# A change to a kernel

A Trainium2 kernel in raw Bass. Each change is traced through the code before it is run; then its result is given, and at the end why.

## The inputs

From the reference program:

~~~python
D_MODEL = 1024
BATCH = 1
SEQ = 512
DEPTH = 1
DEC_BATCH = 8
DEC_SEQ = 4
PAST_LEN = 256
PAGE_SIZE = 128
D_RNN = D_MODEL
RNN_BLOCKS = 16
RNN_BLOCK_W = D_RNN // RNN_BLOCKS
CONV_W = 4
LRU_C = 8.0
N_HEADS = 8
HEAD_DIM = 64
ATT_W = N_HEADS * HEAD_DIM
IDX_HEADS = 8
IDX_DIM = 64
TOPK_MAX = 256
QBLOCK = 128
N_BUCKETS = 32
MAX_DISTANCE = 128
D_FF = ((-(-8 * D_MODEL // 3) + 255) // 256) * 256
P_DIM = 256
EPS = 1e-6
IN_WIDTHS = (D_RNN, D_RNN, ATT_W, ATT_W, ATT_W, IDX_HEADS * IDX_DIM, IDX_DIM, IDX_HEADS, D_MODEL, D_MODEL)
D_IN = sum(IN_WIDTHS)
kernel_name = 'hybrid_rglru_dsa_decoder_step'
~~~

The reference program's inputs, by name, type and shape:

~~~text
x_prompt: float32 [1, 512, 1024]
x_sample: float32 [8, 4, 1024]
p_prompt: float32 [1, 1, 512, 256]
p_sample: float32 [1, 8, 4, 256]
cache_k: float32 [1, 20, 128, 8, 64]
cache_v: float32 [1, 20, 128, 8, 64]
cache_idx_k: float32 [1, 20, 128, 64]
state_rglru_h: float32 [1, 8, 1024]
state_conv: float32 [1, 8, 3, 1024]
page_table: int32 [8, 2]
rel_bias: float32 [32, 8]
norm_mix: float32 [1, 1024]
w_in: float32 [1, 1024, 6216]
conv_w: float32 [1, 4, 1024]
conv_b: float32 [1, 1024]
w_rg_a: float32 [1, 16, 64, 64]
b_rg_a: float32 [1, 1024]
w_rg_x: float32 [1, 16, 64, 64]
b_rg_x: float32 [1, 1024]
lru_lambda: float32 [1, 1024]
w_rnn_out: float32 [1, 1024, 1024]
w_att_out: float32 [1, 512, 1024]
w_o: float32 [1, 1024, 1024]
norm_ffn: float32 [1, 1024]
w_ffn_gate: float32 [1, 1024, 2816]
w_ffn_up: float32 [1, 1024, 2816]
w_ffn_down: float32 [1, 2816, 1024]
norm_ple: float32 [1, 1024]
w_ple_gate: float32 [1, 1024, 1024]
w_ple_proj: float32 [1, 256, 1024]
norm_final: float32 [1024]
~~~

## The kernel

This version passes the check below. Parts that the changes do not touch are left out, as marked.

~~~python
from contextlib import ExitStack
import numpy as np
import concourse.bass as bass
from concourse import mybir
F32 = mybir.dt.float32
F32R = mybir.dt.float32r
I32 = mybir.dt.int32
ALU = mybir.AluOpType
ACT = mybir.ActivationFunctionType
P = 128
D = 1024
DC = D // P
SEQ = 512
NB = 8
NJ = 4
NS = NB * NJ
T = SEQ + NS
HT = T // 2
TT = SEQ // P
NH = 8
HD = 64
ATT = NH * HD
HP = NH // 2
PG = 128
NPG = 2
PAST = NPG * PG
# ... lines 27 to 34 left out
LW = 640
# ... lines 36 to 41 left out
RING = 4
# ... lines 43 to 52 left out
NR = 44
# ... lines 54 to 57 left out
    def w_in(kind, j, cols=P):
        return (kind, j, [("w_in", 0, DC, W_AT[kind] + P * j, cols, "h", 0)])
    def square(kind, j, weight, operand, chunks=DC):
        return (kind, j, [(weight, 0, chunks, P * j, P, operand, 0)])
    tiles = [w_in("iq", j) for j in range(HP)] + [w_in("ik", 0, HD + NH)]
    for kind in ("q", "k", "v"):
        tiles += [w_in(kind, j) for j in range(HP)]
    tiles.append(w_in("xr", 0))
    for c in range(DC):
        tiles += [w_in("xr", c + 1)] * (c + 1 < DC) + [w_in("gr", c)]
# ... lines 68 to 72 left out
    tiles += [square("pp", j, "w_ple_proj", "p", PD // P) for j in range(DC)]
    for f0, fn in FFN_HALVES:
        for f in range(f0, f0 + fn):
            tiles += [square("gate", f, "w_ffn_gate", "h"), square("up", f, "w_ffn_up", "h")]
# ... lines 77 to 82 left out
TILES = plan_tiles()
UNITS = [(t, k, u) for t, (_, _, us) in enumerate(TILES) for k, u in enumerate(us)]
FIRST = {}
# ... lines 86 to 92 left out
    NTH[(_k, _j, _k == "down" and _u[0][1] >= FA)] = _t
LAST_UNIT = {t: n for n, (t, _, _) in enumerate(UNITS)}
# ... lines 95 to 107 stand in the diff
            jobs += ["spt", "spn"]
    for s in range(STEPS):
        jobs.append(("qk", s))
        if s == 3:
            jobs += ["st_a", "st_b"]
# ... lines 113 to 126 left out
def hybrid_decoder_step(nc, a, o):
# ... lines 128 to 130 left out
    def place(name, shape, dt=F32, over=None, plus=0):
        size = 4 * int(np.prod(shape[1:]))
        if over is None:
            spot[name] = free[0]
            free[0] += (size + 31) // 32 * 32
        else:
            spot[name] = spot[over] + plus
        assert spot[name] + size <= 229344, (name, spot[name] + size - 229344)
        return nc.alloc_sbuf_tensor_at(name, shape, dt, offset=spot[name])
# ... lines 140 to 142 left out
    h_hi = place("h_hi", [P, DC, T], F32R)
    h_lo = place("h_lo", [P, DC, T], F32R)
# ... lines 145 to 148 left out
    kT = place("kT", [P, HP, T])
# ... lines 150 to 158 left out
    prmT = place("prmT", [P, DC, NR])
# ... lines 160 to 162 left out
    stat = place("stat", [P, 64])
    sstat = place("sstat", [P, 8])
    top8 = place("top8", [P, 8])
# ... lines 166 to 171 stand in the diff
    idxp = place("idxp", [P, NB * NPG, 2, HD], F32, "act_lo")
    iks = place("iks", [P, NB, PAST], F32, "act_lo", 8192)
    prm = place("prm", [NR, D], F32, "act_lo", 17408)
# ... lines 175 to 186 left out
    vT = place("vT", [P, HP, T], F32, "x")
    ktok = [place(f"ktok{i}", [P, ATT], F32, "act_lo", 2048 * i) for i in range(2)]
    kpg = [place(f"kpg{i}", [P, NPG, ATT], F32, "act_hi", 17408 + 4096 * i) for i in range(2)]
    kts = [place(f"kts{i}", [P, HP, PAST], F32, "act_lo", 17920 + 4096 * i) for i in range(2)]
# ... lines 191 to 215 left out
    pp = place("pp", [P, DC, T], F32, "qT")
    sqacc = place("sqacc", [P, T], F32, "iqT")
    sqt = [place(f"sqt{i}", [P, T], F32, "iqT", 2176 * (1 + i)) for i in range(2)]
    rb = place("rb", [P, T], F32, "iqT", 2176 * 3)
    ytok = place("ytok", [P, TT + 1, D], F32, "h_hi")
    psD = nc.alloc_psum_tensor("psD", [P, 4, 512], F32)
    psX = [nc.alloc_psum_tensor(f"psX{i}", [P, 512], F32)[:] for i in range(4)]
    lines_d = nc.dram_tensor("bias_lines", [NH, P, LW], F32, kind="Internal").ap()
    x_d = nc.dram_tensor("x_saved", [P, DC * T], F32, kind="Internal").ap()
    ctx = ExitStack()
    with ctx:
# ... lines 227 to 230 left out
        w_loaded = sems("w_loaded", RING)
# ... lines 232 to 237 left out
        ik_dup, lines_saved, x_saved = sem("ik_dup"), sem("lines_saved"), sem("x_kept")
# ... lines 239 to 241 left out
        sq_done, rstd_v, rstd_a, diag_ok = sem("sq_done"), sem("rstd_v"), sem("rstd_a"), sem("diag_ok")
        n_t, n_hi, n_lo_v, n_lo_p = sem("n_t"), sem("n_hi"), sem("n_lo_v"), sem("n_lo_p")
        xn_ok, sq_ok, sqacc_ok, rb_v, rb_a = sem("xn_ok"), sem("sq_ok"), sem("sqacc_ok"), sem("rb_v"), sem("rb_a")
# ... lines 245 to 265 left out
        def bank(job):
            return psX[AUX[job] % 2]
        def got_tile(eng, t):
            eng.wait_ge(w_used, LAST_UNIT[t] + 1)
        def got_job(eng, job):
            eng.wait_ge(aux_done, AUX[job] + 1)
        def read_job(ins, job):
            return ins.then_inc(aux_read[AUX[job] % 2], 1)
        def read_tile(ins, t):
            return ins.then_inc(tile_read[t % 2], 1)
        def job_read(eng, job):
            n = AUX[job]
            eng.wait_ge(aux_read[n % 2], n // 2 + 1)
        def tile_is_read(eng, kind, j, last=False):
            t = NTH[(kind, j, last)]
            eng.wait_ge(tile_read[t % 2], t // 2 + 1)
        def all_read(eng, kind, n):
            tile_is_read(eng, kind, n - 2)
            tile_is_read(eng, kind, n - 1)
# ... lines 285 to 291 left out
        U = {k: FIRST[(k, 0)] for k in ("iq", "ik", "q", "k", "v", "xr", "ga", "gb", "wo", "pp", "pg")}
# ... lines 293 to 295 left out
        def _(sp):
            def load(n):
                if n >= len(UNITS):
                    return
                _, _, (w, r0, rc, c0, cc, _, _) = UNITS[n]
                if n >= RING:
                    sp.wait_ge(w_lo, n - RING + 1)
                src = a[w][0, P * r0:P * (r0 + rc), c0:c0 + cc].rearrange("(c p) n -> p c n", p=P)
                sp.dma_start(wraw[:, n % RING, 0:rc, 0:cc], src).then_inc(w_loaded[n % RING], 16)
            def pages(dst, pool, b, got):
                for g in range(NPG):
                    page = sp.value_load(pt[0:1, NPG * b + g:NPG * b + g + 1], min_val=0, max_val=n_pool - 1)
                    src = a[pool][0, bass.ds(page, 1)].rearrange("o s h d -> (o s) (h d)")
                    sp.dma_start(dst[:, g, :], src).then_inc(got, 16)
# ... lines 310 to 312 left out
            for row, name in ((R_MIX, "norm_mix"), (R_FFN, "norm_ffn"), (R_PLE, "norm_ple"), (R_CB, "conv_b"),
                              (R_BA, "b_rg_a"), (R_BX, "b_rg_x"), (R_LAM, "lru_lambda")):
                sp.dma_start(prm[row:row + 1, :], a[name]).then_inc(prm_in, 16)
            sp.dma_start(prm[R_FIN:R_FIN + 1, :], a["norm_final"].rearrange("(o d) -> o d", o=1)).then_inc(prm_in, 16)
            sp.dma_start(prm[R_CW:R_CW + CW, :], a["conv_w"][0]).then_inc(prm_in, 16)
            sp.dma_start(prm[R_SC:R_SH, :], a["state_conv"][0].rearrange("b i d -> (b i) d")).then_inc(prm_in, 16)
            sp.dma_start(prm[R_SH:NR, :], a["state_rglru_h"][0]).then_inc(prm_in, 16)
# ... lines 320 to 325 left out
            for b in range(NB):
                for g in range(NPG):
                    page = sp.value_load(pt[0:1, NPG * b + g:NPG * b + g + 1], min_val=0, max_val=n_pool - 1)
                    src = a["cache_idx_k"][0, bass.ds(page, 1)].rearrange("o s d -> (o s) d")
                    for r in range(2):
                        sp.dma_start(idxp[:, NPG * b + g, r, :], src).then_inc(idxp_in, 16)
# ... lines 332 to 341 stand in the diff
            load(8)
            job_read(sp, "ik")
# ... lines 344 to 367 left out
            for t in range(TT + 1):
                load(17 + t)
                rows = P if t < TT else NS
                job_read(sp, ("kout", t))
                dst = (o["k_prompt"][0, 0, P * t:P * (t + 1)].rearrange("s h d -> s (h d)") if t < TT
                       else o["k_sample"][0].rearrange("b j h d -> (b j) (h d)"))
                sp.dma_start(dst, ktok[t % 2][0:rows, :]).then_inc(ktok_out[t % 2], 16)
# ... lines 375 to 382 stand in the diff
            for t in range(TT + 1):
                job_read(sp, ("vout", t))
                dst = (o["v_prompt"][0, 0, P * t:P * (t + 1)].rearrange("s h d -> s (h d)") if t < TT
                       else o["v_sample"][0].rearrange("b j h d -> (b j) (h d)"))
                sp.dma_start(dst, vtok[:, t, :] if t < TT else vtok_s[:]).then_inc(out_done, 16)
# ... lines 388 to 397 left out
            for h in range(NH):
                if h >= 2:
                    sp.wait_ge(tm_ok, TT * (h - 1))
                src = bass.AP(tensor=lines_d.tensor, offset=LW * P * h + P - 1, ap=[[LW - 1, P], [1, SEQ]])
                sp.dma_start(th[h % 2][:], src).then_inc(th_in[h % 2], 16)
# ... lines 403 to 428 left out
            for t in range(TT + 1):
# ... lines 430 to 432 left out
                dst = (o["y_prompt"][0, P * t:P * (t + 1), :] if t < TT
                       else o["y_sample"].rearrange("b j d -> (b j) d"))
                sp.dma_start(dst, ytok[0:rows, t, :]).then_inc(out_done, 16)
# ... lines 436 to 438 left out
            sp.wait_ge(x_saved, 16)
        @block.scalar
        def _(act):
# ... lines 442 to 447 left out
            def round_weights(n):
                if n >= len(UNITS):
                    return
                _, _, (_, _, rc, _, cc, _, _) = UNITS[n]
                act.wait_ge(w_loaded[n % RING], 16 * (n // RING + 1))
                if n >= RING:
                    act.wait_ge(w_used, n - RING + 1)
                sc.copy(whi[:, n % RING, 0:rc, 0:cc], wraw[:, n % RING, 0:rc, 0:cc]).then_inc(w_hi, 1)
            def norm_hi(k, c):
# ... lines 457 to 463 stand in the diff
                rows = P if t < TT else NS
                act.wait_ge(x_in[t], 16)
# ... lines 466 to 468 left out
                    act.wait_ge(pool_const, 1)
                sc.activation(junk[0:rows, :], xtok[0:rows, t, :], ACT.Square,
# ... lines 471 to 495 stand in the diff
                act.wait_ge(diag_ok, 2)
# ... lines 497 to 502 stand in the diff
            read_tile(sc.copy(two(ik2[0:HD, :]), acc(t)[0:HD]), t)
            round_weights(n + RING)
            n += 1
            def index_relu(s):
                got_job(act, ("idx", s))
# ... lines 508 to 512 left out
            def key_rows(t):
                rows = P if t < TT else NS
                got_job(act, ("kout", t))
                if t >= 2:
                    act.wait_ge(ktok_out[t % 2], 16 * (t // 2))
                else:
                    job_read(act, ("iks", 3))
                    job_read(act, ("iks", 2))
                read_job(sc.copy(ktok[t % 2][0:rows, :], bank(("kout", t))[0:rows, :]), ("kout", t))
            def value_rows(t):
                rows = P if t < TT else NS
                got_job(act, ("vout", t))
                dst = vtok[:, t, :] if t < TT else vtok_s[:]
                read_job(sc.copy(dst, bank(("vout", t))[0:rows, :]), ("vout", t))
            def past_keys(b):
                for g in range(NPG):
                    got_job(act, ("kts", b, g))
                    if b >= 2 and g == 0:
                        act.wait_ge(slogit_b, b - 1)
                    dst = kts[b % 2][:, :, PG * g:PG * (g + 1)]
                    src = bank(("kts", b, g))[:].rearrange("p (m s) -> p m s", s=PG)
                    read_job(sc.copy(dst, src), ("kts", b, g))
            for kind, dst, scale in (("q", qT, HD ** -0.5), ("k", kT, 1.0), ("v", vT, 1.0)):
                for t in tiles_of(kind):
                    j = TILES[t][1]
# ... lines 538 to 559 stand in the diff
                sc.activation(ps_s[:, g, :], ps_s[:, g, :], ACT.Exp, bias=sstat[:, g:g + 1], scale=-1.0,
                              accum_out=sstat[:, 2 + g:3 + g]).then_inc(sexp_ok, 1)
            def sample_turned():
                got_job(act, "spt")
                read_job(sc.copy(pts[:].rearrange("p a g q -> p (a g q)"), bank("spt")), "spt")
                got_job(act, "spn")
                read_job(sc.copy(ptn[:].rearrange("p g q -> p (g q)"), bank("spn")[0:NS, 0:2 * P]), "spn")
            def sample_out_hi():
                act.wait_ge(spv_b, NB)
                for h in range(2):
                    src = psX[2][HD * h:HD * (h + 1), 0:HP * 64].rearrange("p (m b h j) -> p m b h j", m=HP, b=NB, h=2)
                    for m in range(HP):
                        sc.copy(act_hi[HD * h:HD * (h + 1), 8 + m, SEQ:T].rearrange("p (b j) -> p b j", j=NJ),
                                src[:, m, :, h, :]).then_inc(so_hi, 1)
            def conv_line(c, t):
# ... lines 575 to 582 left out
                sc.copy(seqs(xe[s][:, S0:EXT])[:, :, 0:CW - 1],
                        prmT[:, c, R_SC:R_SH].rearrange("p (b i) -> p b i", b=NB)).then_inc(xe_ok, 1)
                sc.copy(xe[s][:, CW - 1:CW - 1 + HT], ps[:, 0, :]).then_inc(xe_ok, 1)
                sc.copy(xe[s][:, CW - 1 + HT:S0], ps[:, 1, 0:SEQ - HT]).then_inc(xe_ok, 1)
# ... lines 587 to 589 left out
                tile_is_read(act, "xr", c)
                if c >= 2:
                    act.wait_ge(u_ok, c - 1)
                sc.activation(xc[s][:], xe[s][:, 0:EO], ACT.Identity, scale=prmT[:, c, R_CW:R_CW + 1],
                              bias=prmT[:, c, R_CB:R_CB + 1]).then_inc(tap0, 1)
# ... lines 595 to 620 left out
            def y_upper(c):
                act.wait_ge(yt_ok, c + 1)
                sc.copy(act_hi[:, c, :], hmul[c % 2][:]).then_inc(y_hi, 1)
# ... lines 624 to 646 left out
            def attend_exp(s):
                w = P * (s % TT + 1)
                job_read(act, ("qk", s))
                sc.activation(pr[s % 3][:, 0:w], pr[s % 3][:, 0:w], ACT.Exp, bias=stat[:, 24 + s % 2:25 + s % 2],
                              scale=-1.0, accum_out=stat[:, 26 + s % 2:27 + s % 2]).then_inc(exp_ok, 1)
# ... lines 652 to 660 left out
            def attend_out_hi(m):
                act.wait_ge(pv_done, 2 * TT * (m + 1))
                sc.copy(act_hi[:, 8 + m, 0:SEQ], psX[3][:]).then_inc(o_hi, 1)
# ... lines 664 to 692 left out
            def upper(dst, k, hi_ok, scale=1.0):
                sc.activation(dst, hmul[k % 2][:], ACT.Copy, scale=scale).then_inc(hi_ok, 1)
            for j in range(DC):
# ... lines 696 to 704 left out
                if j >= 1 and j - 1 <= TT:
                    t = j - 1
                    c0, c1 = (P * t, P * (t + 1)) if t < TT else (SEQ, T)
# ... lines 708 to 718 left out
                sc.activation(sqt[i % 2][:], x[:, c, :], ACT.Square).then_inc(sq_ok, 1)
            for j in range(DC):
# ... lines 721 to 735 stand in the diff
                for f in range(fn):
# ... lines 737 to 756 left out
            act.wait_ge(rb_v, 2)
# ... lines 758 to 760 left out
            for j in range(DC):
# ... lines 762 to 768 left out
                if j >= 1:
                    square(2, j - 1)
                    sc.activation(pp[:, j - 1, :], x[:, j - 1, :], ACT.Copy,
                                  scale=prmT[:, j - 1, R_FIN:R_FIN + 1]).then_inc(xf_ok, 1)
            square(2, DC - 1)
            sc.activation(pp[:, DC - 1, :], x[:, DC - 1, :], ACT.Copy,
                          scale=prmT[:, DC - 1, R_FIN:R_FIN + 1]).then_inc(xf_ok, 1)
# ... lines 776 to 785 left out
        def _(dve):
# ... lines 787 to 792 left out
            def inverse_mean(ap, src):
# ... lines 794 to 843 stand in the diff
                w = LW // 2
                read_job(v.tensor_copy(lines[:, w * k:w * (k + 1)], bank(job)[0:NH, 0:w]), job)
            got_job(dve, "selT")
            read_job(v.tensor_copy(selT[:].rearrange("p g c -> p (g c)"), bank("selT")[:, 0:2 * NS]), "selT")
# ... lines 848 to 861 left out
            v.tensor_scalar(lru[:, 5, :], prmT[:, :, R_BX], 0.5, None, ALU.mult).then_inc(lru_v, 1)
            got_job(dve, "ik")
            kw = HD + NH
            src = bank("ik")[:, 0:(TT + 1) * kw].rearrange("p (t c) -> p t c", c=kw)
# ... lines 866 to 885 left out
            for g in range(2):
                src = bank("iwcol")[:, NH * g:NH * (g + 1)].unsqueeze(1).broadcast_to([P, NB // 2, NH])
# ... lines 888 to 918 left out
            dve.wait_ge(slogit_b, NB)
            dve.wait_ge(bias_in, 16 * 2 * NB // 2 * NJ)
# ... lines 921 to 936 left out
            def sample_out_lo():
                dve.wait_ge(so_hi, 2 * HP)
                for h in range(2):
                    rows = slice(HD * h, HD * (h + 1))
                    src = psX[2][rows, 0:HP * 64].rearrange("p (m b h j) -> p m b h j", m=HP, b=NB, h=2)
# ... lines 942 to 1052 left out
            for j in range(DC):
# ... lines 1054 to 1068 left out
                if j >= 1 and j - 1 <= TT:
                    tt = j - 1
                    c0, c1 = (P * tt, P * (tt + 1)) if tt < TT else (SEQ, T)
                    dve.wait_ge(p_hi_ok, tt + 1)
# ... lines 1073 to 1085 left out
            def row_factor(jobs):
# ... lines 1087 to 1091 left out
                v.reciprocal(rb[:], rb[:]).then_inc(rb_v, 1)
# ... lines 1093 to 1101 left out
            dve.wait_ge(rb_a, 1)
            norm(1, R_FFN, rb[:])
            k = 0
            for half, (f0, fn) in enumerate(FFN_HALVES):
                t0 = FIRST_TILE["gate"] + half * (2 * FA + DC)
                for f in range(fn):
                    t = t0 + 2 * f + 1
                    tile_is_read(dve, "gate", k)
# ... lines 1110 to 1113 left out
                    elif k == 1:
                        dve.wait_ge(n_lo_p, 8)
# ... lines 1116 to 1128 left out
            dve.wait_ge(rb_a, 2)
            norm(2, R_PLE, rb[:])
            for j in range(DC):
# ... lines 1132 to 1134 left out
                tile_is_read(dve, "pp", j)
                if j == 1:
                    dve.wait_ge(n_lo_p, 12)
# ... lines 1138 to 1152 left out
            inverse_mean(stat[:, 40:40 + TT + 1], stat[:, 40:40 + TT + 1]).then_inc(fs_v, 1)
# ... lines 1154 to 1161 left out
        def _(pool):
            g_ = nc.gpsimd
# ... lines 1164 to 1168 left out
            def lower_weights(n):
                if n >= len(UNITS):
                    return
                _, _, (_, _, rc, _, cc, _, _) = UNITS[n]
                s = n % RING
                pool.wait_ge(w_hi, n + 1)
                g_.tensor_tensor(wlo[:, s, 0:rc, 0:cc], wraw[:, s, 0:rc, 0:cc], whi[:, s, 0:rc, 0:cc].bitcast(F32),
# ... lines 1176 to 1182 stand in the diff
                if c == 0:
                    pool.wait_ge(ktok_out[0], 16 * 3)
                    pool.wait_ge(ktok_out[1], 16 * 2)
                if c == 5:
                    pool.wait_ge(spv_b, NB)
# ... lines 1188 to 1192 left out
            def own_new_keys(ap, fill):
# ... lines 1194 to 1196 left out
                return g_.affine_select(out=v, in_=v, compare_op=ALU.is_ge, fill=fill, base=NJ - 1,
                                        pattern=[[NJ, NB], [0, NJ]], channel_multiplier=-1)
            link(g_.memset(ident[:], 0.0))
            g_.affine_select(out=ident[:], in_=ident[:], compare_op=ALU.not_equal, fill=1.0, base=0,
                             pattern=[[-1, P]], channel_multiplier=1).then_inc(ident_ok, 1)
            g_.memset(stat[:], 1.0).then_inc(pool_const, 1)
# ... lines 1203 to 1213 stand in the diff
            v = sel[:].rearrange("p g (b h j) -> p (g b) h j", b=NB // 2, h=NH)
            link(g_.affine_select(out=v, in_=v, compare_op=ALU.not_equal, fill=1.0, base=0,
                                  pattern=[[-NJ, NB], [0, NH], [-1, NJ]], channel_multiplier=1))
            link(g_.memset(hm[:], 1.0))
            link(g_.affine_select(out=hm[:], in_=hm[:], compare_op=ALU.is_ge, fill=0.0, base=0,
                                  pattern=[[-NS, NB // 2], [-NJ, NH]], channel_multiplier=1))
# ... lines 1220 to 1226 stand in the diff
                    for h in range(2):
                        rows = slice(HD * h, HD * (h + 1))
                        dst = iqbd[rows].rearrange("p b (m h j) -> p b m h j", h=2, j=NJ)[:, :, :, h, :]
                        src = iqT[rows, :, SEQ:T].rearrange("p m (b j) -> p b m j", j=NJ)
                        for m in range(HP):
                            g_.tensor_copy(dst[:, :, m, :], src[:, :, m, :]).then_inc(iqbd_ok, 1)
                        pool.wait_ge(iqbd_ok, HP * (h + 1))
                if n == U["xr"]:
                    job_read(pool, ("vout", TT))
                    for s in range(2):
                        ins = g_.memset(xe[s][:, 0:CW - 1], 0.0)
                        if s:
# ... lines 1239 to 1246 stand in the diff
                        w = P * (i + 1)
                        if i == 0:
# ... lines 1249 to 1254 left out
                        g_.tensor_tensor(tm[s % 2][:, 0:w], th[h % 2][:, SEQ - w:SEQ], m[:], ALU.add).then_inc(tm_ok, 1)
# ... lines 1256 to 1266 left out
                if n == U["q"] + HP + 1:
# ... lines 1268 to 1271 left out
                    for h in range(2):
                        rows = slice(HD * h, HD * (h + 1))
                        for m in range(HP):
                            c0 = NJ * (2 * m + h)
# ... lines 1276 to 1279 left out
                    g_.memset(bd[:], 0.0).then_inc(bd_zero, 1)
# ... lines 1281 to 1292 left out
        def _(pe):
            te = nc.tensor
            def start_job(job):
                n = AUX[job]
                if n >= 2:
                    pe.wait_ge(aux_read[n % 2], n // 2)
                return bank(job)
            def end_job(ins):
                return ins.then_inc(aux_done, 1)
            def turn(out, src):
                rows = src.shape[0]
                return te.transpose(out, src, ident[0:rows, 0:rows])
            operands = {"h": (h_hi, h_lo), "y": (act_hi, act_lo), "m": (act_hi, act_lo), "f": (act_hi, act_lo),
                        "p": (p_hi, p_lo)}
            def wait_operand(n, c):
                kind = TILES[UNITS[n][0]][0]
                firsts = (0, FIRST[("gate", 0)], U["pg"])
                if n in firsts:
                    k = firsts.index(n)
                    if c % 2:
                        pe.wait_ge(n_lo_p, 4 * k + c // 2 + 1)
                    else:
                        pe.wait_ge(n_lo_v, 4 * k + c // 2 + 1)
# ... lines 1316 to 1329 left out
            def run(n, first=True, last=True):
                t, part, (_, _, rc, _, cc, operand, k0) = UNITS[n]
                parts = len(TILES[t][2])
                s = n % RING
                if first:
                    if part == 0 and t >= 2:
                        pe.wait_ge(tile_read[t % 2], t // 2)
                    pe.wait_ge(w_lo, n + 1)
                b0 = 2 * (t % 2)
                if operand == "o":
                    hi, lo = act_hi[:, 8:FA, :], act_lo[:, 8:FA, :]
                else:
                    hi, lo = operands[operand][0][:], operands[operand][1][:]
                for c in range(0 if first else rc // 2, rc if last else rc // 2):
                    wait_operand(n, k0 + c)
                    for w, m in ((whi, hi), (whi, lo), (wlo, hi)):
                        for half in range(2):
                            ins = te.matmul(psD[0:cc, b0 + half, 0:HT], w[:, s, c, 0:cc],
                                            m[:, k0 + c, HT * half:HT * (half + 1)],
                                            start=(part == 0 and c == 0 and w is whi and m is hi),
                                            stop=(part == parts - 1 and c == rc - 1 and w is wlo))
                if last:
                    ins.then_inc(w_used, 1)
            def run_around(n, work):
                run(n, last=False)
                work()
                run(n, first=False)
            def x_chunk(c):
                x_bank = start_job(("x", c))
                if c == 0:
                    for t in range(TT):
                        pe.wait_ge(x_in[t], 16)
                for t in range(TT):
                    ins = turn(x_bank[:, P * t:P * (t + 1)], xtok[:, t, P * c:P * (c + 1)])
                end_job(ins)
# ... lines 1365 to 1367 left out
            for c in range(DC):
                ins = turn(b[:, NR * c:NR * (c + 1)], prm[:, P * c:P * (c + 1)])
            end_job(ins)
            b = start_job("xs")
            pe.wait_ge(x_in[TT], 16)
# ... lines 1373 to 1379 stand in the diff
            pe.wait_ge(diag_ok, 2)
            for t in range(TT):
                ins = te.matmul(b[:, P * t:P * (t + 1)], ones[:], diag[:, t, :], start=True, stop=True)
# ... lines 1383 to 1391 stand in the diff
                for k in range(4):
                    ins = turn(b[:, P * k:P * (k + 1)], idxp[:, 4 * n + k].rearrange("p r d -> p (r d)"))
                end_job(ins)
            pe.wait_ge(small_in, 32)
            w = LW // 2
            for k, job in enumerate(("lines_a", "lines_b")):
                b = start_job(job)
                end_job(te.matmul(b[0:NH, 0:w], relb[:], onehot[:, w * k:w * (k + 1)], start=True, stop=True))
            b = start_job("selT")
            pe.wait_ge(pool_const, 2)
# ... lines 1402 to 1409 stand in the diff
            for t in range(TT + 1):
                c0, c1 = (P * t, P * (t + 1)) if t < TT else (SEQ, T)
                ins = turn(b[0:c1 - c0, kw * t:kw * (t + 1)], ikw[0:kw, c0:c1])
            end_job(ins)
            def head_rows(h):
                return slice(HD * (h % 2), HD * (h % 2) + HD)
            def index_dots(s):
                i, h = 1 + s // NH, s % NH
                job = ("idx", s)
                b = start_job(job)
                end_job(te.matmul(b[:, 0:P * (i + 1)], iqT[head_rows(h), h // 2, P * i:P * (i + 1)],
# ... lines 1421 to 1427 stand in the diff
            job_read(pe, "selT")
            b = start_job("iwcol")
# ... lines 1430 to 1443 left out
            run(U["k"])
            b = start_job("sidx")
            pe.wait_ge(rs_ok, 2)
# ... lines 1447 to 1468 stand in the diff
                job_read(pe, ("kts", q, 1))
                rows = slice(NS * (q % 4), NS * (q % 4) + NS)
                out = psX[2 + q // 4]
                for m in range(HP):
                    te.matmul(out[rows, 0:PAST], qbd[:, q, m, :], kts[q % 2][:, m, :], start=(m == 0),
                              stop=(m == HP - 1), tile_position=(0, NS * (q % 4)))
                for m in range(HP):
# ... lines 1476 to 1495 stand in the diff
                    if g == 0 and k == 0:
                        pe.wait_ge(xc_ok, c + 1)
# ... lines 1498 to 1501 left out
            def past_values(q):
                pe.wait_ge(kpg_in[q % 2], 16 * NPG * (NB // 2 + q // 2 + 1))
                g, r = q // 4, q % 4
                for m in range(HP):
                    out = psX[2][:, 64 * m + 8 * q:64 * m + 8 * q + 8]
                    c0 = NS * r + 8 * m
# ... lines 1508 to 1592 left out
            for n in range(U["gb"] + 1, U["wo"]):
                run(n)
                k = n - U["gb"]
                if k >= 2 and k % 2 == 0 and k // 2 - 1 <= TT:
                    t = k // 2 - 1
                    c0, c1 = (P * t, P * (t + 1)) if t < TT else (SEQ, T)
# ... lines 1599 to 1619 left out
            for t in range(TT + 1):
                c0, c1 = (P * t, P * (t + 1)) if t < TT else (SEQ, T)
# ... lines 1622 to 1645 left out
    arrays, ins, outs = {}, {}, {}
# ... lines 1647 to 1650 left out
        ins[name] = nc.dram_tensor(f"in_{name}", array.shape, _mybir.dt.from_np(array.dtype),
                                   kind="ExternalInput").ap()
# ... lines 1653 to 1657 left out
~~~

## The check

Each version is built for the chip and then run in the instruction-level simulator with its race detector on. The run must end, and the outputs must be finite and agree with the reference within bounds. A version can fail by a data race, a semaphore race, a deadlock, NaN or inf, wrong values, a read of memory that it has not written, or a refusal by the build. The simulator fills memory that was never written with NaN and refuses most reads of bytes that still belong to an earlier tile.

## Change 1, to the kernel above

~~~diff
--- before.py
+++ after.py
@@ -95,13 +95,14 @@
 STEPS = NH * TT
 OROW_CHUNK = 5
 def plan_aux():
-    jobs = ["prm", "xs"] + [("x", c) for c in range(4)] + ["rstd_a", "rstd_b"] + [("x", c) for c in range(4, DC)]
+    jobs = ["prm", "xs", ("x", 0), ("x", 1), "rstd_a", "rstd_b"] + [("x", c) for c in range(2, DC)]
     jobs += [("iks", n) for n in range(4)] + ["lines_a", "lines_b", "selT"]
     jobs += ["ik"] + [("idx", s) for s in range(NH * (TT - 1))] + ["iwcol", "sidx"]
     jobs += [("kout", t) for t in range(TT + 1)]
-    for b in range(NB):
+    for b in range(NB - 1):
         jobs += [("kts", b, 0), ("kts", b, 1)]
-    jobs += [("vout", t) for t in range(TT + 1)] + [("smask", 0), ("smask", 1)]
+    jobs += [("vout", 0), ("vout", 1), ("kts", NB - 1, 0), ("kts", NB - 1, 1), ("vout", 2), ("vout", 3), ("vout", TT)]
+    jobs += [("smask", 0), ("smask", 1)]
     for c in range(DC):
         jobs += [("gate", c, 0, 0), ("gate", c, 0, 1), ("gate", c, 1, 0), ("gate", c, 1, 1)]
         if c == 0:
@@ -166,6 +167,7 @@
     pt = place("pt", [1, NB * NPG], I32)
     hmul = [place(f"hmul{i}", [P, T]) for i in range(2)]
     tail = place("tail", [P, 1120])
+    nbuf = hmul + [place(f"nbuf{i}", [P, T], F32, "tail", 4 * T * i) for i in range(2)]
     xtok = place("xtok", [P, TT + 1, D], F32, "act_hi")
     rb0 = place("rb0", [P, T], F32, "act_hi", 20480)
     lines = place("lines", [NH, LW], F32, "act_hi", 22656)
@@ -332,10 +334,11 @@
             job_read(sp, ("x", DC - 2))
             job_read(sp, ("x", DC - 1))
             sp.dma_start(x_d, x[:].rearrange("p c t -> p (c t)")).then_inc(x_saved, 16)
+            load(RING)
             job_read(sp, "lines_a")
             job_read(sp, "lines_b")
             sp.dma_start(lines_d, lines[:].unsqueeze(1).broadcast_to([NH, P, LW])).then_inc(lines_saved, 16)
-            for n in range(RING, 8):
+            for n in range(RING + 1, 8):
                 load(n)
             tile_is_read(sp, "ik", 0)
             sp.dma_start(ik2[HD:P, :], ikw[0:HD, :]).then_inc(ik_dup, 16)
@@ -375,8 +378,8 @@
             for b in range(2, NB):
                 job_read(sp, ("kts", b - 2, 1))
                 pages(kpg[b % 2], "cache_k", b, kpg_in[b % 2])
-                if 20 + b <= 24:
-                    load(20 + b)
+                if b in (2, 3, 5):
+                    load({2: 22, 3: 23, 5: 24}[b])
             for b in range(2):
                 job_read(sp, ("kts", NB - 2 + b, 1))
                 pages(kpg[b], "cache_v", b, kpg_in[b])
@@ -457,7 +460,7 @@
                 act.wait_ge(n_t, DC * k + c + 1)
                 if k and c == 0:
                     act.wait_ge(w_used, h_last[k])
-                sc.copy(h_hi[:, c, :], hmul[c % 2][:]).then_inc(n_hi, 1)
+                sc.copy(h_hi[:, c, :], nbuf[c % 4][:]).then_inc(n_hi, 1)
             def root(dst, src, signal):
                 sc.activation(dst, src, ACT.Sqrt).then_inc(signal, 1)
             for t in range(TT + 1):
@@ -471,25 +474,29 @@
                               accum_out=stat[0:rows, t:t + 1]).then_inc(sq_done, 1)
             got_job(act, "prm")
             read_job(sc.copy(prmT[:], bank("prm")[:, 0:DC * NR].rearrange("p (c r) -> p c r", r=NR)), "prm")
+            act.wait_ge(rstd_v, 2)
+            root(stat[:, 16:16 + TT + 1], stat[:, 8:8 + TT + 1], rstd_a)
             got_job(act, "xs")
             read_job(sc.copy(x[:, :, SEQ:T], bank("xs")[:, 0:DC * NS].rearrange("p (c s) -> p c s", s=NS)), "xs")
-            for c in range(0, DC, 2):
+            def x_chunk(c):
                 got_job(act, ("x", c))
                 read_job(sc.copy(x[:, c, 0:SEQ], bank(("x", c))), ("x", c))
-                if c == 2:
-                    act.wait_ge(rstd_v, 2)
-                    root(stat[:, 16:16 + TT + 1], stat[:, 8:8 + TT + 1], rstd_a)
+            x_chunk(0)
+            round_weights(0)
+            x_chunk(2)
+            x_chunk(4)
+            x_chunk(5)
+            norm_hi(0, 0)
+            x_chunk(6)
+            norm_hi(0, 1)
+            x_chunk(7)
+            for c in range(2, DC):
+                if c % 2:
+                    round_weights(c // 2)
+                norm_hi(0, c)
             job_read(act, "prm")
             link(sc.activation(lru[:, 0, :], prmT[:, :, R_LAM], ACT.Abs))
             sc.activation(lru[:, 1, :], lru[:, 0, :], ACT.Exp, scale=-1.0).then_inc(lru_a, 1)
-            for c in range(DC):
-                norm_hi(0, c)
-                if c < RING:
-                    round_weights(c)
-            for n in range(4):
-                got_job(act, ("iks", n))
-                dst = iks[:, 2 * n:2 * n + 2, :].rearrange("p b s -> p (b s)")
-                read_job(sc.copy(dst, bank(("iks", n))), ("iks", n))
             n = 0
             for t in tiles_of("iq"):
                 got_tile(act, t)
@@ -497,6 +504,11 @@
                 read_tile(sc.copy(two(iqT[:, t, :]), acc(t)), t)
                 round_weights(n + RING)
                 n += 1
+                if n == 1:
+                    for k in range(4):
+                        got_job(act, ("iks", k))
+                        dst = iks[:, 2 * k:2 * k + 2, :].rearrange("p b s -> p (b s)")
+                        read_job(sc.copy(dst, bank(("iks", k))), ("iks", k))
             t = tiles_of("ik")[0]
             got_tile(act, t)
             link(sc.copy(two(ikw[0:HD + NH, :]), acc(t)[0:HD + NH]))
@@ -538,22 +550,32 @@
                     if kind == "q":
                         for s in range(6 * j, 6 * j + 6):
                             index_relu(s)
+                    if kind == "v":
+                        if j == 0:
+                            act.wait_ge(x_saved, 16)
+                            key_rows(0)
+                        elif j == 1:
+                            key_rows(2)
+                        elif j == 2:
+                            key_rows(TT)
+                            past_keys(0)
+                        else:
+                            past_keys(2)
                     got_tile(act, t)
-                    if kind == "v" and j == 0:
-                        act.wait_ge(x_saved, 16)
                     read_tile(sc.activation(two(dst[:, j, :]), acc(t), ACT.Copy, scale=scale), t)
                     round_weights(n + RING)
                     n += 1
-                    if kind == "v":
-                        if j == 0:
-                            for tt in range(TT + 1):
-                                key_rows(tt)
-                        else:
-                            for b in (2 * j - 2, 2 * j - 1):
-                                past_keys(b)
-            for b in (6, 7):
-                past_keys(b)
-            for tt in range(TT + 1):
+                    if kind == "v" and j <= 1:
+                        key_rows(2 * j + 1)
+                    elif kind == "v":
+                        past_keys(2 * j - 3)
+            past_keys(4)
+            past_keys(5)
+            past_keys(6)
+            value_rows(0)
+            value_rows(1)
+            past_keys(7)
+            for tt in range(2, TT + 1):
                 value_rows(tt)
             def sample_exp(g):
                 job_read(act, ("smask", g))
@@ -721,15 +743,19 @@
                 round_weights(n + RING)
                 n += 1
                 square(0, j)
-            act.wait_ge(rb_v, 1)
-            root(rb[:], rb[:], rb_a)
             for j in range(DC):
                 t = FIRST_TILE["pp"] + j
-                norm_hi(1, j)
+                if j == 4:
+                    act.wait_ge(rb_v, 1)
+                    root(rb[:], rb[:], rb_a)
+                if j >= 4:
+                    norm_hi(1, j - 4)
                 got_tile(act, t)
                 read_tile(sc.copy(two(pp[:, j, :]), acc(t)), t)
                 round_weights(n + RING)
                 n += 1
+            for j in range(4, DC):
+                norm_hi(1, j)
             k = 0
             for half, (f0, fn) in enumerate(FFN_HALVES):
                 t0 = FIRST_TILE["gate"] + half * (2 * FA + DC)
@@ -794,50 +820,44 @@
                 link(v.tensor_scalar(ap, src, 1.0 / D, EPS, ALU.mult, ALU.add))
                 return v.reciprocal(ap, ap)
             def norm_scale(k, c, gain, factor):
-                i = DC * k + c
-                if c >= 2:
-                    dve.wait_ge(n_hi, i - 1)
-                    if c % 2:
-                        dve.wait_ge(n_lo_p, 4 * k + (c - 2) // 2 + 1)
-                    else:
-                        dve.wait_ge(n_lo_v, 4 * k + (c - 2) // 2 + 1)
-                v.scalar_tensor_tensor(hmul[c % 2][:], x[:, c, :], prmT[:, c, gain:gain + 1], factor,
+                if c >= 4:
+                    dve.wait_ge(n_hi, DC * k + c - 3)
+                    dve.wait_ge(n_lo_p if c % 2 else n_lo_v, 4 * k + c // 2 - 1)
+                v.scalar_tensor_tensor(nbuf[c % 4][:], x[:, c, :], prmT[:, c, gain:gain + 1], factor,
                                        ALU.mult, ALU.mult).then_inc(n_t, 1)
             def norm_lo(k, c):
                 dve.wait_ge(n_hi, DC * k + c + 1)
-                v.tensor_tensor(h_lo[:, c, :], hmul[c % 2][:], h_hi[:, c, :].bitcast(F32), ALU.subtract)\
+                v.tensor_tensor(h_lo[:, c, :], nbuf[c % 4][:], h_hi[:, c, :].bitcast(F32), ALU.subtract)\
                     .then_inc(n_lo_v, 1)
             def norm(k, gain, factor):
                 for c in range(DC):
+                    if k == 0:
+                        job_read(dve, ("x", c))
                     norm_scale(k, c, gain, factor)
-                    if c % 2 == 0:
-                        norm_lo(k, c)
+                    if c % 2:
+                        norm_lo(k, c - 1)
             v.memset(ones[:], 1.0).then_inc(ones_ok, 1)
             dve.wait_ge(ident_ok, 2)
-            got_job(dve, ("x", 1))
-            read_job(v.tensor_copy(x[:, 1, 0:SEQ], bank(("x", 1))), ("x", 1))
             dve.wait_ge(sq_done, TT + 1)
             inverse_mean(stat[:, 8:8 + TT + 1], stat[:, 0:TT + 1]).then_inc(rstd_v, 2)
-            got_job(dve, ("x", 3))
-            read_job(v.tensor_copy(x[:, 3, 0:SEQ], bank(("x", 3))), ("x", 3))
             dve.wait_ge(rstd_a, 1)
             for t in range(TT):
                 ins = v.tensor_scalar(diag[:, t, :], ident[:], stat[:, 16 + t:17 + t], None, ALU.mult)
             ins.then_inc(diag_ok, 1)
             v.tensor_scalar(diag[0:NS, TT, 0:NS], ident[0:NS, 0:NS], stat[0:NS, 16 + TT:17 + TT], None, ALU.mult)\
                 .then_inc(diag_ok, 1)
+            got_job(dve, ("x", 1))
+            read_job(v.tensor_copy(x[:, 1, 0:SEQ], bank(("x", 1))), ("x", 1))
             got_job(dve, "rstd_a")
             read_job(v.tensor_copy(rb0[:, 0:SEQ], bank("rstd_a")), "rstd_a")
             got_job(dve, "rstd_b")
             read_job(v.tensor_copy(rb0[:, SEQ:T], bank("rstd_b")[:, 0:NS]), "rstd_b")
-            for c in (5, 7):
-                got_job(dve, ("x", c))
-                read_job(v.tensor_copy(x[:, c, 0:SEQ], bank(("x", c))), ("x", c))
+            got_job(dve, ("x", 3))
+            read_job(v.tensor_copy(x[:, 3, 0:SEQ], bank(("x", 3))), ("x", 3))
             job_read(dve, "rstd_a")
             job_read(dve, "rstd_b")
             job_read(dve, "prm")
-            job_read(dve, ("x", DC - 2))
-            job_read(dve, ("x", DC - 1))
+            job_read(dve, "xs")
             norm(0, R_MIX, rb0[:])
             for k, job in enumerate(("lines_a", "lines_b")):
                 got_job(dve, job)
@@ -1176,7 +1196,7 @@
                                  ALU.subtract).then_inc(w_lo, 1)
             def norm_lo(k, c):
                 pool.wait_ge(n_hi, DC * k + c + 1)
-                g_.tensor_tensor(h_lo[:, c, :], hmul[c % 2][:], h_hi[:, c, :].bitcast(F32), ALU.subtract)\
+                g_.tensor_tensor(h_lo[:, c, :], nbuf[c % 4][:], h_hi[:, c, :].bitcast(F32), ALU.subtract)\
                     .then_inc(n_lo_p, 1)
             def y_lower(c):
                 pool.wait_ge(y_hi, c + 1)
@@ -1203,11 +1223,11 @@
             g_.memset(iwtok[:], 0.0).then_inc(ident_ok, 1)
             link(g_.memset(mask0[:], 0.0))
             link(causal(mask0[:], OFF))
-            for c in range(DC):
-                if c < RING:
-                    lower_weights(c)
-                if c % 2:
-                    norm_lo(0, c)
+            lower_weights(0)
+            for c in range(1, DC, 2):
+                norm_lo(0, c)
+                if c < DC - 1:
+                    lower_weights(1 + c // 2)
             job_read(pool, ("x", DC - 2))
             job_read(pool, ("x", DC - 1))
             link(g_.memset(sel[:], 0.0))
@@ -1220,7 +1240,7 @@
             g_.affine_select(out=hm[:], in_=hm[:], compare_op=ALU.is_ge, fill=0.0, base=NJ - 1,
                              pattern=[[NS, NB // 2], [NJ, NH]], channel_multiplier=-1).then_inc(pool_const, 1)
             for n in range(len(UNITS)):
-                if n == U["iq"] + HP - 1:
+                if n == U["q"] + 1:
                     all_read(pool, "iq", HP)
                     pool.wait_ge(n_t, DC)
                     link(g_.memset(iqbd[:], 0.0))
@@ -1239,8 +1259,11 @@
                             ins.then_inc(bd_zero, 1)
                         else:
                             link(ins)
-                if n - U["pp"] in range(1, DC, 2):
-                    norm_lo(1, n - U["pp"])
+                if n == FIRST[("gate", 0)] - 2:
+                    norm_lo(1, 1)
+                if n == FIRST[("gate", 0)]:
+                    for c in range(3, DC, 2):
+                        norm_lo(1, c)
                 if U["ga"] <= n < U["gb"]:
                     for s in (2 * (n - U["ga"]), 2 * (n - U["ga"]) + 1):
                         h, i = s // TT, s % TT
@@ -1373,7 +1396,7 @@
             for c in range(DC):
                 ins = turn(b[:, NS * c:NS * (c + 1)], xtok[0:NS, TT, P * c:P * (c + 1)])
             end_job(ins)
-            for c in range(4):
+            for c in range(2):
                 x_chunk(c)
             b = start_job("rstd_a")
             pe.wait_ge(ones_ok, 1)
@@ -1383,9 +1406,10 @@
             end_job(ins)
             b = start_job("rstd_b")
             end_job(te.matmul(b[:, 0:NS], ones[0:NS, :], diag[0:NS, TT, 0:NS], start=True, stop=True))
-            for c in range(4, DC):
+            for c in range(2, DC):
                 x_chunk(c)
             run(0)
+            run(1)
             pe.wait_ge(idxp_in, 16 * 2 * NB * NPG)
             for n in range(4):
                 b = start_job(("iks", n))
@@ -1402,8 +1426,9 @@
             for g in range(2):
                 ins = turn(b[:, NS * g:NS * (g + 1)], sel[:, g, :])
             end_job(ins)
-            for n in range(1, U["q"]):
+            for n in range(2, U["q"]):
                 run(n)
+            run(U["q"], last=False)
             b = start_job("ik")
             tile_is_read(pe, "ik", 0)
             kw = HD + NH
@@ -1421,7 +1446,7 @@
                                   ik2[head_rows(h), 0:P * (i + 1)], start=True, stop=True))
             pe.wait_ge(ik_dup, 16)
             for j in range(HP):
-                run(U["q"] + j)
+                run(U["q"] + j, first=j > 0)
                 for s in range(6 * j, 6 * j + 6):
                     index_dots(s)
             pe.wait_ge(iwcol_ok, 1)
@@ -1447,22 +1472,22 @@
             for g in range(2):
                 ins = te.matmul(b[0:NS, 0:SK], selT[:, g, :], rs_s[:, g, :], start=(g == 0), stop=(g == 1))
             end_job(ins)
-            for n in range(U["k"] + 1, U["v"] + 1):
+            for n in range(U["k"] + 1, U["v"]):
                 run(n)
-            all_read(pe, "k", HP)
-            for t in range(TT + 1):
+            def rows_out(kind, src, t):
                 c0, c1 = (P * t, P * (t + 1)) if t < TT else (SEQ, T)
-                b = start_job(("kout", t))
+                b = start_job((kind, t))
                 for m in range(HP):
-                    ins = turn(b[0:c1 - c0, P * m:P * (m + 1)], kT[:, m, c0:c1])
+                    ins = turn(b[0:c1 - c0, P * m:P * (m + 1)], src[:, m, c0:c1])
                 end_job(ins)
-            def past_logits(q):
+            def past_turn(q):
                 pe.wait_ge(kpg_in[q % 2], 16 * NPG * (q // 2 + 1))
                 for g in range(NPG):
                     b = start_job(("kts", q, g))
                     for m in range(HP):
                         ins = turn(b[:, PG * m:PG * (m + 1)], kpg[q % 2][:, g, P * m:P * (m + 1)])
                     end_job(ins)
+            def past_logits(q):
                 if q == 0:
                     pe.wait_ge(qbd_ok, 2 * HP)
                 job_read(pe, ("kts", q, 0))
@@ -1476,20 +1501,33 @@
                     ins = te.matmul(out[rows, PAST:SK], qbd[:, q, m, :], kT[:, m, SEQ:T], start=(m == 0),
                                     stop=(m == HP - 1), tile_position=(0, NS * (q % 4)))
                 ins.then_inc(slogit_b, 1)
-            for j in range(1, HP):
-                run(U["v"] + j)
-                past_logits(2 * j - 2)
-                past_logits(2 * j - 1)
-            run(U["xr"])
-            past_logits(6)
+            def k_rows_first():
+                all_read(pe, "k", HP)
+                rows_out("kout", kT, 0)
+            run_around(U["v"], k_rows_first)
+            rows_out("kout", kT, 1)
+            run_around(U["v"] + 1, lambda: rows_out("kout", kT, 2))
+            rows_out("kout", kT, 3)
+            def k_rows_last():
+                rows_out("kout", kT, TT)
+                past_turn(0)
+            def past_step(q):
+                past_turn(q)
+                past_logits(q - 1)
+            run_around(U["v"] + 2, k_rows_last)
+            past_step(1)
+            run_around(U["v"] + 3, lambda: past_step(2))
+            past_step(3)
+            run_around(U["xr"], lambda: past_step(4))
+            past_step(5)
+            past_step(6)
+            all_read(pe, "v", HP)
+            rows_out("vout", vT, 0)
+            rows_out("vout", vT, 1)
+            past_step(7)
+            for t in range(2, TT + 1):
+                rows_out("vout", vT, t)
             past_logits(7)
-            all_read(pe, "v", HP)
-            for t in range(TT + 1):
-                c0, c1 = (P * t, P * (t + 1)) if t < TT else (SEQ, T)
-                b = start_job(("vout", t))
-                for m in range(HP):
-                    ins = turn(b[0:c1 - c0, P * m:P * (m + 1)], vT[:, m, c0:c1])
-                end_job(ins)
             def gate_sums(c, g):
                 for k in range(2):
                     b = start_job(("gate", c, g, k))
~~~

### Trace

Step 1. The hunks, in order.
- `plan_aux`: `rstd_a/b` move ahead of x 2..7; `vout` 0 and 1 move ahead of `kts` 7.
- `nbuf`: two `hmul` buffers plus two of [P,544] over `tail`.
- SP: `load(RING)` is earlier; loads 22, 23, 24 sit at b = 2, 3, 5.
- ACT: `norm_hi` reads `nbuf[c % 4]`; the start is reordered; `iks` copies follow tile iq0; v-phase copies are interleaved; `root(rb)` and `norm_hi(1, ·)` move later in the pp loop.
- DVE: `norm_scale` and `norm_lo` use a ring of four, and the x copies move.
- Pool: lower-weight and `norm_lo` order, `iqbd` at `U["q"] + 1`, `norm_lo(1, ·)` near gate 0.
- PE: x chunks, `run(1)`, split runs, `past_turn` separated from `past_logits`.

Step 2. Job numbers. New order: prm 0, xs 1, x0 2, x1 3, rstd_a 4, rstd_b 5, x2..x7 6..11, iks 12..15, lines 16 and 17, selT 18, ik 19, idx 20..43, iwcol 44, sidx 45, kout 46..50, kts0..6 51..64, vout0/1 65/66, kts7 67/68, vout2..4 69..71, smask 72/73. PE starts them in this order: `past_step(6)`, vout0, vout1, `past_step(7)`, vout2..4. The total is unchanged. `start_job` requires all earlier jobs of its parity to be read, so the increments of `aux_read` by ACT and DVE are ordered and a threshold cannot be met by the wrong job.

Step 3. Does the start deadlock? ACT copies prm, then waits `rstd_v` 2. DVE gives it after `ident_ok` and `sq_done`, with no PE dependence. ACT then roots and copies xs; PE can start x1 (odd count 1). DVE builds diag before reading x1; PE's rstd_a needs x0 read (even count 2), which ACT does next. rstd_b needs x1 read, which DVE does after diag. x2 needs rstd_a read, x3 needs rstd_b read; both are DVE copies that come next. x5 needs x3 read, which DVE does before `norm`. ACT's x2, x4, x5 can all finish, so nothing waits in a ring here.

Step 4. The ring of four with k = 0. DVE runs scale0, scale1, lo0 (`n_hi` 1), scale2, scale3, lo2 (`n_hi` 3), scale4. ACT's `norm_hi(0,0)` needs `n_t` 1 and `norm_hi(0,2)` needs `n_t` 3, issued after lo0. c=4 waits `n_hi` 1 and `n_lo_v` 1: the two readers of buffer 0. c=5 waits `n_hi` 2 and `n_lo_p` 1. c=7 waits `n_hi` 4 and `n_lo_p` 2. Each value counts exactly the former users of that buffer.

Pool: lower(0), lo1, lower(1), lo3, lower(2), lo5, lower(3), lo7. ACT: `round_weights(1)` precedes `norm_hi(0,3)`, 2 precedes 5, 3 precedes 7. Pool's lower(1) waits `w_hi` 2, which ACT gives after only `norm_hi(0,2)`; lo3 then waits `n_hi` 4. DVE's c=7 is met by lo3. No cycle.

Step 5. Dropped DVE waits: the old waits on x6 and x7 before `norm`. Each chunk now has `job_read(dve, ("x", c))`, and the sample columns have `job_read(dve, "xs")`. `rb0` starts at byte 20480 of act_hi, just past xtok's 20480 bytes, so xtok is not touched. x, prmT and rb0 are covered for their first read.

Step 6. `nbuf` space: 2 × 2176 = 4352 bytes inside tail's 4480. It is SBUF F32, legal for ACT, DVE and Pool. Other users of `tail` are in lines left out; nothing printed conflicts.

Step 7. Weights and iks. `load(4)` waits `w_lo` 1, which Pool gives early. PE runs units 0 and 1, on PSUM banks 0..1 and 2..3 of psD, then iks. iks2 needs iks0 read: ACT does that after tile iq0 and `round_weights(4)`, which needs `load(4)` and `w_used` 1. The load now precedes SP's wait for lines_a; had it stayed behind it, ACT would have waited on SP, SP on lines_a, and lines_a on iks2. The move breaks that ring. `load(5)` waits for lines_b, which needs only iks3 and then DVE's reads by order.

Step 8. `run(U["q"], last=False)` is unit 5, psD banks 2..3, needing tiles 1 and 3 read, and `w_lo` 6. The "ik" transposes go to psX, another bank. The second half continues with chunks 4..7 with `start` false, since `start` needs c == 0. Accumulation stays whole.

Step 9. `iqbd` at n = 6: it needs iq2 and iq3 read and `n_t` 8, both past by then. Nothing in the printed lines reads it.

Step 10. The v phase. ACT: kout0, v0, kout1, kout2, v1, kout3, kout4, kts0, v2, kts1, kts2, v3, kts3..6, vout0, vout1, kts7, vout2..4. PE: half v0, kout0, rest, kout1, half v1, kout2, rest, kout3, half v2, kout4, kts0, rest, kts1, logits0, half v3, kts2, logits1, rest, kts3, logits2, half xr, kts4, logits3, rest.
`past_keys(2)` waits `slogit_b` 1: logits0 precedes kts2 in PE order. `past_keys(b)` waits b−1, meaning logits b−2, given in `past_step(b-1)`. The buffer `kts[b % 2]` is thus free. kts(7,0), job 67, needs vout0 read; ACT reads it before `past_keys(7)`, which waits 6, given by logits5 in `past_step(6)`.
MATMULs complete in program order, as the Trainium skill's TensorE page states, so an increment on the last matmul covers the earlier ones.

Step 11. SP there: `load(22)` waits `w_lo` 19, from `round_weights(18)` at v1. `load(23)` needs round 19 at v2, before kts1 is read. `load(24)` needs round 20 at v3, done before kts(3,1). cache_v pages follow the reads of kts6 and kts7, the last users of kpg0 and kpg1.

Step 12. vout0 and vout1 are now copied while logits 6 and 7 are still to come. vT is complete by `all_read(pe, "v", HP)`. Whether vtok shares bytes with qbd or kts is in lines left out; no printed line says it does.

Step 13. Norm 1. Let p = U["pp"]. ACT: j=4 root, hi0; j=5 hi1; j=6 hi2; j=7 hi3; then hi4..7. Pool at p+6 does lo1 (`n_hi` 10), after lower(p+9), which ACT's j=5 allows. DVE c=5 waits `n_lo_p` 5: that lo1. Pool at p+8 does lo3, after lower(p+11), from ACT's j=7. That rounding waits `w_used` p+8, the last pp unit, which needs no norm-1 operand. DVE c=7 waits `n_lo_p` 6, lo3. PE's gate unit waits per chunk and blocks nobody that feeds it. For FFN, `wait_ge(n_lo_p, 8)` still covers hmul[1].
pp is written before rb now, but its tile being ready places all earlier PE reads of qT before it.

Step 14. Norm 2 has looser waits in DVE than before; its ACT and Pool sites are left out. scale1 ahead of lo0 only provides values earlier.

Step 15. Weighing. Every traced count and cycle closes. The riskiest new access is the reuse of the `tail` halves through `nbuf`, closed within the ring by `dve.wait_ge(n_hi, DC * k + c - 3)` and the `n_lo` wait beside it. The unseen overlays of `tail` and vtok remain as doubt. The forecast is that it passes.

Verdict before the run: it passes the check (chance of passing: 77 in 100).

### Result

The version passed the check.

## Why change 1 passed

A near version deadlocked:

~~~text
DeadlockException: Deadlock detected!
simulate(): machine quiescent with 39 timeline(s) still parked — deadlock:
  core 0 I-1381: parked on SemWait { wait: SyncWait { sync_type: semaphore, id: 100, ant_name: Some("w_loaded0"), wait_mode: sem_ge_imm, wait_value: Some(32), wait_reg: None }, receive_overhead_ns: 4 }
  core 0 I-2878: parked on SemWait { wait: SyncWait { sync_type: semaphore, id: 109, ant_name: Some("aux_done"), wait_mode: sem_ge_imm, wait_value: Some(17), wait_reg: None }, receive_overhead_ns: 7 }
[cut]
~~~

From that version to this one:

~~~diff
--- before.py
+++ after.py
@@ -335,8 +335,9 @@
             job_read(sp, ("x", DC - 1))
             sp.dma_start(x_d, x[:].rearrange("p c t -> p (c t)")).then_inc(x_saved, 16)
+            load(RING)
             job_read(sp, "lines_a")
             job_read(sp, "lines_b")
             sp.dma_start(lines_d, lines[:].unsqueeze(1).broadcast_to([NH, P, LW])).then_inc(lines_saved, 16)
-            for n in range(RING, 8):
+            for n in range(RING + 1, 8):
                 load(n)
             tile_is_read(sp, "ik", 0)
@@ -1259,6 +1260,8 @@
                         else:
                             link(ins)
+                if n == FIRST[("gate", 0)] - 2:
+                    norm_lo(1, 1)
                 if n == FIRST[("gate", 0)]:
-                    for c in range(1, DC, 2):
+                    for c in range(3, DC, 2):
                         norm_lo(1, c)
                 if U["ga"] <= n < U["gb"]:
~~~

The place most easily broken is the moved `iks` copy. ACT now makes it inside the `iq` loop after `round_weights(n + RING)`, so for n = 0 it first needs weight unit 4. `load(RING)`, printed before `job_read(sp, "lines_a")`, keeps this safe: the load itself waits only for `w_lo` 1, which `lower_weights(0)` gives, and the reads of x6 and x7 that SP awaits ahead of it come before the `iq` loop.

The near version lacked that line, so unit 4 loaded only after SP's waits on both lines jobs. Its message fits. `w_loaded0` at 32 is `16 * (n // RING + 1)` for n = 4, so I-1381 is ACT in `round_weights(4)`. `aux_done` at 17 is `AUX[job] + 1` for job 16, `lines_a`, which DVE awaits with `got_job` (I-2878).

The rest of the ring is likely, since the message is cut: PE cannot start iks 2 (job 14) until iks 0 (job 12) is read; ACT would read it after unit 4; SP awaits the read of `lines_a`, job 16, which lies behind job 14. The rule is in the code: `start_job` waits for the previous job of the same parity.

That run stopped before the feed-forward part, so it does not show whether the earlier `norm_lo(1, 1)` was needed (not run alone).

On a chip. No chip run of this version is shown, and a pass in the simulator leaves that open.

The trace in hindsight. Step 7 decided it: it named the ring that the near version met, "ACT would have waited on SP, SP on lines_a, and lines_a on iks2", and the moved load that breaks it. Steps 3, 4, 10, 11 and 13 close the other waits, and their job numbers and thresholds recount correctly. Steps 6 and 12 left the other users of `tail` and the placement of `vtok` open because those lines are left out; the pass with the race detector on settles both for the simulator only. Steps 9 and 13 place `lower_weights(n + RING)` in Pool's loop, which is also not printed, and step 14 leaves the norm 2 sites unseen.

To carry over. When a copy that frees a shared bank is moved behind a wait for a weight load, follow that load on its issuing queue and check that no wait ahead of it depends on a later job of the same bank.
